# A change to a kernel

A Trainium2 kernel in Tile. Each change is traced through the code before it is run; then its result is given, and at the end why.

## The inputs

From the reference program:

~~~python
D_MODEL = 1024
BATCH = 1
SEQ = 256
DEPTH = 2
DEC_BATCH = 8
DEC_SEQ = 1
PAST_LEN = 256
PAGE_SIZE = 128
HEAD_DIM = 64
MIX_WIDTH = D_MODEL
A_HEADS = (MIX_WIDTH // 2) // HEAD_DIM
A_WIDTH = A_HEADS * HEAD_DIM
B_WIDTH = MIX_WIDTH - A_WIDTH
B_GROUPS = 4
B_GROUP_DIM = B_WIDTH // B_GROUPS
CHUNK = 128
MOBA_BLOCK = 256
MOBA_TOPK = 3
ROPE_THETA = 500000.0
ROPE_DIMS = HEAD_DIM // 4
C_HEADS = (MIX_WIDTH // 2) // HEAD_DIM
C_WIDTH = C_HEADS * HEAD_DIM
D_WIDTH = MIX_WIDTH - C_WIDTH
POOL_WINDOWS = (2, 4, 8, 16)
POOL_GROUPS = len(POOL_WINDOWS)
POOL_GROUP_DIM = D_WIDTH // POOL_GROUPS
POOL_STATE = max(POOL_WINDOWS) - 1
Q_BLOCK = 128
D_FF = ((8 * D_MODEL // 3 + 255) // 256) * 256
CONV_W = 3
EPS = 1e-6
kernel_name = "moba_gmlp_stickbreaking_pool_convffn_step"
~~~

The reference program's inputs, by name, type and shape:

~~~text
x_prompt: float32 [1, 256, 1024]
x_sample: float32 [8, 1, 1024]
cache_l0_kv: float32 [20, 128, 2, 8, 64]
cache_l1_kv: float32 [20, 128, 2, 8, 64]
page_table: int32 [8, 2]
state_l1_pool: float32 [8, 15, 512]
state_ffn_conv: float32 [2, 8, 2, 2816]
l0_norm: float32 [1024]
l0_w_in: float32 [1024, 2560]
l0_sgu_gain: float32 [512]
l0_sgu_w: float32 [4, 128, 128]
l0_sgu_b: float32 [4, 128]
l0_w_out: float32 [1024, 1024]
l1_norm: float32 [1024]
l1_w_in: float32 [1024, 2048]
l1_pool_w: float32 [4, 128, 128]
l1_pool_scale: float32 [512]
l1_w_out: float32 [1024, 1024]
ffn_norm: float32 [2, 1024]
ffn_w_gate: float32 [2, 1024, 2816]
ffn_w_up: float32 [2, 1024, 2816]
ffn_conv_w: float32 [2, 3, 2816]
ffn_conv_b: float32 [2, 2816]
ffn_w_down: float32 [2, 2816, 1024]
final_norm: float32 [1024]
~~~

## The kernel

This version passes the check below.

~~~python
from contextlib import ExitStack
import numpy as np
import concourse.bass as bass
import concourse.tile as tile
from concourse import mybir
from concourse._compat import with_exitstack
F32 = mybir.dt.float32
F32R = mybir.dt.float32r
BF16 = mybir.dt.bfloat16
I32 = mybir.dt.int32
AF = mybir.ActivationFunctionType
ALU = mybir.AluOpType
AX = mybir.AxisListType
PSUM = bass.MemoryType.PSUM
P = 128
D = 1024
KD = D // P
SEQ = 256
NS = 8
T = SEQ + NS
HD = 64
NH = 8
PAST = 256
PAGE = 128
NPG = PAST // PAGE
NPHYS = 20
DFF = 2816
NF = DFF // P
EPS = 1e-6
MMB = 4
JN = 5
KQ = 5
PINM = 8
SQL = 2
XD = (1, 2, 4, 8)
WARM = 8
YD = ((0, 1), (1, 3), (3, 5), (5, 7), (7, 8))
SC0 = 9
SGL = 6
GG = 16
GM = 12
GV = 13.5
GN = 16.1
SQK = 5
STR = 7
SSO = 9.5
STP = 12
GT = 17
GA = 17.5
VP = 17
SAV = 18
AVS = 18.5
MSK = 4.5
KL = 0
VL = 9
SQ = 4
SMO = -0.5
VL1 = 4
SQ1 = 4.5
ZQ0 = 5
ZQ1 = 1
ZC = 1
PM = 13
ZSS = 4.75
ZSC = 6
ZSA = 13
ZSO = 14.75
NA = 4
NB_ = 0.5
NEG = -1e30
SCALE = HD ** -0.5
POOLW = (2, 4, 8, 16)
NST = 15
def _split_order(ms, ks, group):
    half = len(ks) // 2
    out = []
    head, rest = ms[:group], ms[group:]
    for part in (ks[:half], ks[half:]):
        for m in head:
            out += [(m, k) for k in part]
    for m in rest:
        out += [(m, k) for k in ks]
    return out
def _phases():
    k8 = list(range(KD))
    in0 = [(n, t) for n in ("q", "k", "bv", "bu", "v") for t in range(4)]
    q0 = [(m, k) for k in range(KQ) for m in in0[:4]] + [(m, k) for m in in0[:4] for k in range(KQ, KD)]
    in1 = [(n, t) for n in ("q", "k") for t in range(4)]
    in1 += [("u", t) for t in (3, 2, 1, 0)] + [("v", t) for t in range(4)]
    m8 = [("o", t) for t in range(8)]
    kb = [4, 5, 6, 7, 0, 1, 2, 3]
    ff = [(n, j) for j in range(NF) for n in ("g", "u")]
    kf = list(range(NF))
    ph = []
    for l, ins in enumerate((in0, in1)):
        ph.append((f"in{l}", _split_order(ins, k8, 4) if l else q0 + [(m, k) for m in in0[4:] for k in k8]))
        ph.append((f"out{l}", _split_order(m8, kb, 4)))
        ph.append((f"ff{l}", _split_order(ff, k8, 4)))
        ph.append((f"dn{l}", [(m, k) for m in m8 for k in kf]))
    return ph
_PHASES = _phases()
_NB = sum(len(o) for _, o in _PHASES)
C8 = 6
_CHUNKS = [8] * C8 + [16] * ((_NB - 8 * C8) // 16)
assert sum(_CHUNKS) == _NB
_COLS = {"in0": {"q": 0, "k": 4, "v": 8, "bu": 12, "bv": 16}, "in1": {"q": 0, "k": 4, "v": 8, "u": 12}}
def _pack_weights(w_in0, w_out0, w_in1, w_out1, gate, up, down):
    def blocks(w):
        kt, mt = w.shape[0] // P, w.shape[1] // P
        return w.reshape(kt, P, mt, P).transpose(2, 0, 1, 3).reshape(mt * kt, P, P), kt
    mats = {"in0": w_in0, "out0": w_out0, "in1": w_in1, "out1": w_out1}
    for l in range(2):
        mats[f"g{l}"], mats[f"u{l}"], mats[f"dn{l}"] = gate[l], up[l], down[l]
    base, kts, parts, n = {}, {}, [], 0
    for name, w in mats.items():
        b, kts[name] = blocks(w)
        base[name] = n
        parts.append(b)
        n += b.shape[0]
    allb = np.concatenate(parts)
    idx = []
    for ph, order in _PHASES:
        for (n_, t), k in order:
            if ph in _COLS:
                name, m = ph, _COLS[ph][n_] + t
            elif ph.startswith("ff"):
                name, m = n_ + ph[2], t
            else:
                name, m = ph, t
            idx.append(base[name] + m * kts[name] + k)
    out, o = [], 0
    for c in _CHUNKS:
        out.append(allb[np.array(idx[o:o + c])].transpose(1, 0, 2).reshape(-1))
        o += c
    return np.concatenate(out)
_VEC = {}
def _vec_layout():
    o = 0
    for n, w in (("n1", 8), ("f0", 8), ("f1", 8), ("fin", 8), ("sg", 4), ("ps", 4),
                 ("cw", 2 * 3 * NF), ("cb", 2 * NF), ("w00", 4), ("b00", 4)):
        _VEC[n] = (o, w)
        o += w
    return o
_NVEC = _vec_layout()
_CST = {}
def _consts():
    f = np.float32
    parts = []
    def add(name, a):
        full = np.zeros((P, a.shape[1]), f)
        full[: a.shape[0]] = a
        _CST[name] = (sum(x.shape[1] for x in parts), a.shape[1])
        parts.append(full)
    half = 8
    inv = (f(500000.0) ** (-(np.arange(half, dtype=f) * f(2.0) / f(16)))).astype(f)
    pos = np.concatenate([np.arange(SEQ), np.full(NS, PAST)]).astype(f)
    ang = (pos[None, :] * inv[:, None]).astype(f)
    c, s = np.cos(ang.astype(np.float64)).astype(f), np.sin(ang.astype(np.float64)).astype(f)
    C, S = np.ones((P, T), f), np.zeros((P, T), f)
    for b in (0, 64):
        C[b:b + 8], C[b + 8:b + 16] = c, c
        S[b:b + 8], S[b + 8:b + 16] = -s, s
    r = np.arange(P)
    global _ROPE
    _ROPE = np.ascontiguousarray(np.concatenate([C, S], 1))
    add("ident", np.eye(P, dtype=f))
    add("negU", -(r[:, None] >= r[None, :]).astype(f))
    add("m0", np.where(r[None, :] > r[:, None], f(NEG), f(0)).astype(f))
    add("m1", np.where(r[:, None] >= r[None, :], f(NEG), f(0)).astype(f))
    g32, h32 = r // 32, r % 32
    used = (h32 < 2 * NS)[:, None]
    ts = np.arange(4 * NS)[None, :]
    add("sm", (used & (g32[:, None] == ts // NS) & (h32[:, None] // 2 == ts % NS)).astype(f))
    add("hs", (used & (h32[:, None] % 2 == r[None, :] // HD)).astype(f))
    add("icnt", np.concatenate([np.tile((f(1) / np.minimum(np.arange(16) + 1, w).astype(f))[None, :], (P, 1)) for w in POOLW], 1))
    return np.ascontiguousarray(np.concatenate(parts, 1))
_CST_ARR = _consts()
_INS = [
    ("w", (_NB * P * P,)), ("x", (P, KD + KD * T)), ("vec", (P, _NVEC)), ("cst", _CST_ARR.shape), ("rope", (P, 2 * T)),
    ("kt0", (NPHYS, P, 512)), ("vp0", (NPHYS, P, 512)), ("kt1", (NPHYS, P, 512)), ("vp1", (NPHYS, P, 512)),
    ("cstate", (P, 2 * NF * 2 * NS)), ("pstate", (P, 4 * NS * NST)),
    ("sguw", (P, 512)), ("sgub", (P, 512)), ("poolw", (P, 512)),
]
_OUTS = [
    ("y", (KD, P, T)), ("k0", (P, 4, T)), ("v0", (P, 4, T)), ("bvn", (P, 4, NS)),
    ("k1", (P, 4, T)), ("v1", (P, 4, T)), ("poolp", (P, 4, NST)), ("pools", (P, 4, NS, NST)),
    ("cv0", (P, NF, 10)), ("cv1", (P, NF, 10)), ("cs0", (P, NF, NS)), ("cs1", (P, NF, NS)),
]
@with_exitstack
def tile_decoder_step(ctx: ExitStack, tc: tile.TileContext, a):
    nc = tc.nc
    v, s, g, pe = nc.vector, nc.scalar, nc.gpsimd, nc.tensor
    con = ctx.enter_context(tc.tile_pool(name="con", bufs=1))
    rawp = ctx.enter_context(tc.tile_pool(name="rawp", bufs=3))
    wsp = ctx.enter_context(tc.tile_pool(name="wsp", bufs=4))
    up = ctx.enter_context(tc.tile_pool(name="up", bufs=24))
    pp = ctx.enter_context(tc.tile_pool(name="pp", bufs=4))
    sm = ctx.enter_context(tc.tile_pool(name="sm", bufs=3))
    psm = ctx.enter_context(tc.tile_pool(name="psm", bufs=8, space=PSUM))
    def f4(name, shape=(P, 4, T), dt=F32):
        return up.tile(list(shape), dt, tag="u", name=name)
    def mv(name):
        return [f4(f"{name}_{x}", dt=F32R) for x in "hl"]
    def hl(tiles, k):
        return tiles[k // 4][0][:, k % 4, :], tiles[k // 4][1][:, k % 4, :]
    def at(name):
        return psm.tile([P, 512], F32, tag="at", name=name)
    XG = con.tile([P, KD + KD * T], F32, name="XG")
    GAIN = XG[:, :KD]
    X = XG[:, KD:].rearrange("p (m t) -> p m t", t=T)
    VEC = con.tile([P, _NVEC], F32, name="VEC")
    CST = con.tile([P, _CST_ARR.shape[1]], F32, name="CST")
    PT = con.tile([1, NS * NPG], I32, name="PT")
    CSTATE = con.tile([P, 2, NF, 2, NS], F32, name="CSTATE")
    C0 = con.tile([P, 2, NF, NS], F32, name="C0")
    PALL = con.tile([P, 4, NS, 16], F32, name="PALL")
    def vec(n):
        o, w = _VEC[n]
        return VEC[:, o:o + w]
    def cst(n):
        o, w = _CST[n]
        return CST[:, o:o + w]
    chunk_of, off = {}, 0
    coff = []
    for ci, c in enumerate(_CHUNKS):
        coff.append(off)
        for t in range(off // 8, (off + c) // 8):
            chunk_of[t] = ci
        off += c
    NT = _NB // 8
    raws, splits = {}, {}
    def raw(ci):
        if ci not in raws:
            n = _CHUNKS[ci] * P
            r = rawp.tile([P, n], F32, tag="raw", name=f"raw{ci}")
            o = coff[ci] * P * P
            src = a["w"][o:o + P * n].rearrange("(p f) -> p f", p=P)
            raws[ci] = r
            if ci == 0:
                return lambda c, e: nc.sync.dma_start(r[:, c * P:e * P], src[:, c * P:e * P])
            nc.sync.dma_start(r, src)
        return raws[ci]
    LOOK = 3
    pos = [0]
    def split(t):
        for tt in range(len(splits), min(t + (LOOK if pos[0] else 0), NT - 1) + 1):
            ci = chunk_of[tt]
            for c in range(ci, min(ci + 3, len(_CHUNKS))):
                raw(c)
            o = (tt * 8 - coff[ci]) * P
            src = raws[ci][:, o:o + 8 * P]
            h = wsp.tile([P, 8 * P], F32R, tag="wh", name=f"wh{tt}")
            l = wsp.tile([P, 8 * P], F32R, tag="wl", name=f"wl{tt}")
            splits[tt] = (h, l)
            if tt == 0:
                def piece(c, e, h=h, l=l, src=src):
                    c, e = c * P, e * P
                    tc.keep_in_program_order(v.tensor_copy(h[:, c:e], src[:, c:e]))
                    tc.keep_in_program_order(v.tensor_tensor(l[:, c:e], src[:, c:e], h[:, c:e].bitcast(F32), ALU.subtract))
                return piece
            s.activation(h, src, AF.Copy)
            v.tensor_tensor(l, src, h.bitcast(F32), ALU.subtract)
        return splits[t]
    def run(order, rhs, evac, hooks=None):
        hooks = sorted((hooks or {}).items())
        n = 0
        seen, left, ps = {}, {}, {}
        for m, k in order:
            left[m] = left.get(m, 0) + 1
        for m, k in order:
            i = pos[0]
            pos[0] += 1
            h, l = split(i // 8)
            c = (i % 8) * P
            if m not in ps:
                ps[m] = psm.tile([P, 512], F32, tag="at", name=f"mm{i}")
                first = True
            else:
                first = False
            left[m] -= 1
            o = ps[m][:, :T]
            xh, xl = rhs(m, k)
            pe.matmul(o, h[:, c:c + P], xh, start=first, stop=False)
            pe.matmul(o, h[:, c:c + P], xl, start=False, stop=False)
            pe.matmul(o, l[:, c:c + P], xh, start=False, stop=left[m] == 0)
            if left[m] == 0:
                evac(m, o)
            n += 1
            while hooks and n >= 8 * (hooks[0][0] + 1):
                for f in hooks.pop(0)[1]:
                    f()
    orders = dict(_PHASES)
    CS = f4("ropecs", (P, 2, T))
    xcut = [0] + [KD + e * T for e in XD]
    for b, e in zip(xcut, xcut[1:]):
        nc.scalar.dma_start(XG[:, b:e], a["x"][:, b:e])
    part = raw(0)
    part(0, 2)
    part(2, 4)
    part(4, 8)
    raw(1)
    raw(2)
    s.preload_act_table_set("natural_log_exp_and_others")
    warm = con.tile([P, 512], BF16, name="warm")
    v.memset(warm, 1.0)
    pw = at("warm")
    for i in range(WARM):
        tc.keep_in_program_order(pe.matmul(pw, warm[:, :P], warm, start=i == 0, stop=i == WARM - 1))
    def late(dst, src):
        tc.keep_in_program_order(nc.sync.dma_start(dst, src))
    ident = cst("ident")
    ones = con.tile([P, P], F32, name="ones")
    v.memset(ones, 1.0)
    nones = con.tile([P, P], F32, name="nones")
    v.memset(nones, -1.0)
    epst = con.tile([P, 1], F32, name="epst")
    v.memset(epst, EPS)
    def operand_tile(dst, m, src, gain, pin=False):
        h, l = dst[0][:, m % 4, :], dst[1][:, m % 4, :]
        i = s.activation(h, src, AF.Copy, scale=gain)
        j = v.scalar_tensor_tensor(l, src, gain, h.bitcast(F32), ALU.mult, ALU.subtract)
        if pin:
            tc.keep_in_program_order(i)
            tc.keep_in_program_order(j)
    class Norm:
        def __init__(self, name, two=False):
            self.name, self.two, self.last = name, two, []
            self.acc = None
        def add(self, m, pin=False):
            q = sm.tile([P, T], F32, tag="sq", name=f"sq_{self.name}{m}")
            i = s.activation(q, X[:, m, :], AF.Square)
            if pin:
                tc.keep_in_program_order(i)
            if m == KD - 1 and self.two:
                self.last.append(q)
            elif self.acc is None:
                self.acc = q
            elif m == 1:
                n = sm.tile([P, T], F32, tag="acc", name=f"acc_{self.name}", bufs=2)
                g.tensor_tensor(n, self.acc, q, ALU.add)
                self.acc = n
            else:
                g.tensor_tensor(self.acc, self.acc, q, ALU.add)
        def finish(self):
            return rstd_of([self.acc] + self.last, 1.0 / D, self.name)
    def rstd_of(parts, scale, name):
        p = at(f"ns_{name}")
        for i, x in enumerate(parts):
            pe.matmul(p[:, :T], ones, x, start=i == 0, stop=i == len(parts) - 1)
        R = sm.tile([P, T], F32, tag="R", name=f"R_{name}", bufs=2)
        s.activation(R, p[:, :T], AF.Ln, bias=epst, scale=scale)
        s.activation(R, R, AF.Exp, scale=-0.5)
        return R
    def halves(h, l, src):
        s.activation(h, src, AF.Copy)
        v.tensor_tensor(l, src, h.bitcast(F32), ALU.subtract)
    regs = []
    def page_list(cache, name):
        tiles, todo = [], []
        def load(i):
            if len(regs) <= i:
                regs.append(nc.sync.value_load(PT[0:1, i:i + 1], min_val=0, max_val=NPHYS - 1))
            if i % NPG == 0:
                tiles.append(f4(f"{name}_{i}", (P, NPG, 512)))
            late(tiles[i // NPG][:, i % NPG, :], cache[bass.ds(regs[i], 1), :, :].rearrange("o p f -> (o p) f"))
        return tiles, [lambda i=i: load(i) for i in range(NS * NPG)]
    def drip_of(todo, n):
        def f():
            for _ in range(min(n, len(todo))):
                todo.pop(0)()
        return f
    def sample_q(q4, name):
        qz = f4(f"qz_{name}", (P, 4, NS, 32))
        g.memset(qz, 0.0)
        flat = qz.rearrange("p t s c -> p t (s c)")
        for c in range(2):
            b = 64 * c
            v.tensor_copy(flat[b:b + 64, :, c::34], q4[b:b + 64, :, SEQ:T])
        return qz
    def sample_score(ps, qz, kt, seqs):
        for sq in seqs:
            for t in range(4):
                pe.matmul(ps[32 * t:32 * t + 32, :PAST].rearrange("p (g k) -> p g k", g=NPG), qz[:, t, sq, :],
                          kt[sq][:, :, t * P:(t + 1) * P], start=sq == 0, stop=sq == NS - 1, skip_group_check=True)
    def to_pz(src, fn):
        for pg in range(NPG):
            s.activation(PZ[:, pg, :, 0:NH].rearrange("p s (t c) -> p t s c", c=2),
                         src[:, pg * P:(pg + 1) * P].rearrange("p (t x) -> p t x", x=32)[:, :, :2 * NS].rearrange("p t (s c) -> p t s c", c=2), fn)
    def sample_av(msk, pz, vtiles, gr, name):
        pv = at(f"pv_{name}{gr}")
        for pg in range(NPG):
            for j in range(4):
                sq = 4 * gr + j
                mm = pe.matmul(pv[32 * j:32 * j + 32, :], pz[:, pg, sq, :], vtiles[sq][:, pg, :],
                               start=pg == 0, stop=pg == NPG - 1)
                if gr or pg or j:
                    tc.keep_in_program_order(mm)
        s.activation(msk[:, gr], pv, AF.Copy)
    def sample_av_of(st, pz, vtiles, gr, name):
        return lambda: sample_av(st["msk"], pz, vtiles, gr, name)
    def sample_out(msk, name):
        out = []
        for gr in range(2):
            po = at(f"po_{name}{gr}")
            for t in range(4):
                pe.transpose(po[:, 126 * t:126 * t + P], msk[:, gr, t * P:(t + 1) * P], ident)
            for c in range(2):
                out.append((64 * c, 4 * gr, po[64 * c:64 * c + 64, c::32].rearrange("p (t s) -> p t s", s=4)))
        return out
    PZ = con.tile([P, NPG, NS, 32], F32, name="PZ")
    g.memset(PZ, 0.0)
    def v_pair(vt, src, t, name):
        p = at(f"vtp_{name}{t}")
        for kb in range(2):
            pe.transpose(p[:, kb * P:(kb + 1) * P], src[:, kb * P:(kb + 1) * P], ident)
        s.activation(vt[:, :, t * P:(t + 1) * P], p[:, :2 * P].rearrange("p (b d) -> p b d", b=2), AF.Copy)
    def av(name, vt, w, cat):
        pavs = [at(f"pav{name}_{t}") for t in range(4)]
        for t, pav in enumerate(pavs):
            for hh in range(2):
                o, h = pav[64 * hh:64 * hh + 64, :SEQ], 2 * t + hh
                m1 = pe.matmul(o, vt[:, 0, h * HD:(h + 1) * HD], w[t][:, hh, :SEQ], start=True, stop=False)
                if h:
                    tc.keep_in_program_order(m1)
                tc.keep_in_program_order(pe.matmul(o[:, P:], vt[:, 1, h * HD:(h + 1) * HD], w[t][:, hh, SEQ:], start=False, stop=True))
        for t, pav in enumerate(pavs):
            halves(cat[0][:, t, :SEQ], cat[1][:, t, :SEQ], pav[:, :SEQ])
    def gelu_set():
        tc.keep_in_program_order(s.preload_act_table_set("gelu_apprx_tanh_and_others"))
    def lnexp():
        tc.keep_in_program_order(s.preload_act_table_set("natural_log_exp_and_others"))
    class Hooks(dict):
        def at(self, n, f, *args):
            self.setdefault(n, []).append(lambda: f(*args))
    def conv_prep(l):
        cw = vec("cw")
        w = lambda i: cw[:, (l * 3 + i) * NF:(l * 3 + i + 1) * NF].unsqueeze(2).to_broadcast([P, NF, NS])
        t = sm.tile([P, NF, NS], F32, tag="cprep", name=f"cprep{l}", bufs=1)
        g.tensor_tensor(C0[:, l], CSTATE[:, l, :, 0, :], w(0), ALU.mult)
        g.tensor_tensor(t, CSTATE[:, l, :, 1, :], w(1), ALU.mult)
        g.tensor_tensor(C0[:, l], C0[:, l], t, ALU.add)
        nc.sync.dma_start(a[f"cs{l}"], CSTATE[:, l, :, 1, :])
    def ffn(l, xg, R, down_evac, hooks=None):
        cw, cb = vec("cw"), vec("cb")
        wc = lambda i, j: cw[:, (l * 3 + i) * NF + j:(l * 3 + i) * NF + j + 1]
        cvo = sm.tile([P, NF, 10], F32, tag="cvo", name=f"cvo{l}", bufs=1)
        act = [mv(f"a{l}_{i}") for i in range((NF + 3) // 4)]
        xn = [mv(f"xn{l}{i}") for i in range(2)]
        gain = vec(f"f{l}")
        half = {}
        def normalise(m):
            z = sm.tile([P, T], F32, tag="rz", name=f"xr{l}{m}", bufs=2)
            g.tensor_tensor(z, X[:, m, :], R, ALU.mult)
            operand_tile(xn[m // 4], m, z, gain[:, m:m + 1])
        def evac(m, o):
            n, j = m
            if n == "g":
                wk = f4(f"wk{l}_{j}", (P, 2, T))
                C = wk[:, 0, :]
                if j < JN:
                    G = wk[:, 1, :]
                    v.tensor_tensor(G, o, R, ALU.mult)
                else:
                    G = o
                s.activation(C, G, AF.Identity, scale=wc(2, j), bias=cb[:, l * NF + j:l * NF + j + 1])
                v.scalar_tensor_tensor(C[:, 1:SEQ], G[:, 0:SEQ - 1], wc(1, j), C[:, 1:SEQ], ALU.mult, ALU.add)
                v.scalar_tensor_tensor(C[:, 2:SEQ], G[:, 0:SEQ - 2], wc(0, j), C[:, 2:SEQ], ALU.mult, ALU.add)
                v.tensor_tensor(C[:, SEQ:T], C[:, SEQ:T], C0[:, l, j, :], ALU.add)
                s.activation(cvo[:, j, :], G[:, SEQ - 2:T], AF.Copy)
                s.activation(C, C, AF.Gelu_apprx_tanh)
                half[j] = wk
            else:
                wk = half.pop(j)
                C, A = wk[:, 0, :], wk[:, 1, :]
                if j < JN:
                    v.tensor_tensor(A, o, R, ALU.mult)
                    g.tensor_tensor(A, A, C, ALU.mult)
                else:
                    v.tensor_tensor(A, o, C, ALU.mult)
                halves(*hl(act, j), A)
        hk = Hooks()
        for m in range(KD):
            hk.at(NA + NB_ * m, normalise, m)
        run(orders[f"ff{l}"], lambda m, k: hl(xg if m[1] < JN else xn, k), evac, hk)
        nc.sync.dma_start(a[f"cv{l}"], cvo)
        lnexp()
        run(orders[f"dn{l}"], lambda m, k: hl(act, k), down_evac, hooks)
    def residual(gain, name, operand=True):
        xg = [mv(f"xg_{name}{i}") for i in range(2)] if operand else None
        nrm = Norm(name, not operand)
        def evac(m, o):
            m = m[1]
            v.tensor_tensor(X[:, m, :], X[:, m, :], o, ALU.add)
            if operand:
                operand_tile(xg[m // 4], m, X[:, m, :], gain[:, m:m + 1])
            nrm.add(m)
            if not operand:
                s.activation(X[:, m, :], X[:, m, :], AF.Copy, scale=gain[:, m:m + 1])
        return xg, nrm, evac
    def pick(xg):
        return lambda m, k: hl(xg, k)
    def sub(ph, names):
        return [(m, k) for m, k in orders[ph] if m[0] in names]
    xg = [mv(f"xg_0{i}") for i in range(2)]
    nrm = Norm("n0", True)
    piece = split(0)
    pieces = [(0, 2), (2, 4), (4, 8)]
    for m in range(KD):
        if pieces:
            piece(*pieces.pop(0))
        operand_tile(xg[m // 4], m, X[:, m, :], GAIN[:, m:m + 1], pin=m < PINM)
        if m >= SQL:
            nrm.add(m - SQL, pin=m < PINM)
    for m in range(KD - SQL, KD):
        nrm.add(m)
    raw(3)
    late(CS, a["rope"].rearrange("p (c t) -> p c t", c=2))
    split(1)
    raw(4)
    late(VEC, a["vec"])
    late(PT, a["pt"])
    late(CST, a["cst"])
    R = nrm.finish()
    rope = f4("rope")
    v.tensor_tensor(rope[:, 0, :], CS[:, 0, :], R, ALU.mult)
    v.scalar_tensor_tensor(rope[:, 2, :], CS[:, 1, :], SCALE, R, ALU.mult, ALU.mult)
    v.tensor_tensor(rope[:, 1, :], CS[:, 1, :], R, ALU.mult)
    maskb0 = con.tile([P, 384], BF16, name="maskb0")
    maskb1 = con.tile([P, 384], BF16, name="maskb1")
    identb = con.tile([P, P], BF16, name="identb")
    def two(x):
        return x.rearrange("p (b k) -> p b k", k=P)[:, 0:3:2, :]
    def masks():
        tc.keep_in_program_order(v.tensor_copy(maskb0[:, 0:P], cst("m0")))
        v.tensor_copy(maskb0[:, SEQ:384], cst("m0"))
        v.tensor_copy(maskb1[:, 0:P], cst("m1"))
        v.tensor_copy(maskb1[:, SEQ:384], cst("m1"))
        v.tensor_copy(identb, ident)
    q4, k4, v4 = f4("q4"), f4("k4"), f4("v4")
    bv4, bu4 = f4("bv4"), f4("bu4")
    shuf = [(i ^ 8) if i < 16 else i for i in range(32)]
    def in0_evac(m, o):
        n, t = m
        if n in "qk":
            d = (q4 if n == "q" else k4)[:, t, :]
            z = sm.tile([P, T], F32, tag="rz", name=f"rz_{n}{t}", bufs=2)
            v.stream_shuffle(z, o, shuf)
            if n == "q":
                v.scalar_tensor_tensor(d, o, SCALE, rope[:, 0, :], ALU.mult, ALU.mult)
            else:
                v.tensor_tensor(d, o, rope[:, 0, :], ALU.mult)
            g.tensor_tensor(z, z, rope[:, 2 if n == "q" else 1, :], ALU.mult)
            v.tensor_tensor(d, d, z, ALU.add)
        else:
            v.tensor_tensor({"v": v4, "bv": bv4, "bu": bu4}[n][:, t, :], o, R, ALU.mult)
    ktiles, kload = page_list(a["kt0"], "K0")
    vtiles, vload = page_list(a["vp0"], "V0")
    st0 = {}
    vt = f4("vt0", (P, 2, 512))
    catA, catB = mv("catA0"), mv("catB0")
    def heads(t):
        return [(q4[b:b + 64, t, :], k4[b:b + 64, t, :]) for b in (0, 64)]
    def s_qk(t):
        pss, hd = [at(f"S0_{2 * t + i}") for i in range(4)], heads(t) + heads(t + 1)
        for ps in pss:
            pe.matmul(two(ps), identb, two(maskb0), start=True, stop=False, skip_group_check=True)
        for x in (0, 2):
            for ps, (qh, kh) in list(zip(pss, hd))[x:x + 2]:
                tc.keep_in_program_order(pe.matmul(ps[:, 0:P], qh[:, 0:P], kh[:, 0:P], start=False, stop=False, skip_group_check=True))
            for ps, (qh, kh) in list(zip(pss, hd))[x:x + 2]:
                tc.keep_in_program_order(pe.matmul(ps[:, P:384], qh[:, P:SEQ], kh[:, 0:SEQ], start=False, stop=True, skip_group_check=True))
        for i, ps in enumerate(pss):
            s_soft(2 * t + i, ps)
    def s_soft(h, ps):
        st = sm.tile([P, 4], F32, tag="st", name=f"st0_{h}")
        v.tensor_reduce(st[:, 0:1], ps[:, 0:P], AX.X, ALU.max, negate=True)
        v.tensor_reduce(st[:, 1:2], ps[:, P:384], AX.X, ALU.max, negate=True)
        pr = pp.tile([P, 384], F32, tag="p", name=f"p0_{h}")
        s.activation(pr[:, 0:P], ps[:, 0:P], AF.Exp, bias=st[:, 0:1], accum_out=st[:, 2:3])
        s.activation(pr[:, P:384], ps[:, P:384], AF.Exp, bias=st[:, 1:2], accum_out=st[:, 3:4])
        v.reciprocal(st[:, 2:4], st[:, 2:4])
        s.activation(pr[:, 0:P], pr[:, 0:P], AF.Copy, scale=st[:, 2:3])
        s.activation(pr[:, P:384], pr[:, P:384], AF.Copy, scale=st[:, 3:4])
        st0["p", h] = pr
    def s_tr(h):
        pr = st0.pop(("p", h))
        if h % 2 == 0:
            st0["pT", h // 2] = f4(f"pT0_{h // 2}", (P, 2, 384))
        pt = at(f"pt0_{h}")
        for i in range(3):
            pe.transpose(pt[:, i * P:(i + 1) * P], pr[:, i * P:(i + 1) * P], ident)
        s.activation(st0["pT", h // 2][:, h % 2, :], pt[:, :384], AF.Copy)
    def s_av():
        av("0", vt, [st0.pop(("pT", t)) for t in range(4)], catA)
    L1 = PAST + 1
    def sm_soft():
        own = sm.tile([P, 4, 32], F32, tag="own", name="own", bufs=1)
        g.memset(own, 0.0)
        for c in range(2):
            b = 64 * c
            v.tensor_tensor(own[b:b + 64, :, c:2 * NS:2], q4[b:b + 64, :, SEQ:T], k4[b:b + 64, :, SEQ:T], ALU.mult)
        pS = st0["sc"]
        for t in range(4):
            pe.matmul(pS[32 * t:32 * t + 32, PAST:L1], own[:, t, :], ones[:, 0:1], start=True, stop=True, skip_group_check=True)
        st = sm.tile([P, 2], F32, tag="sts", name="sts", bufs=1)
        v.tensor_reduce(st[:, 0:1], pS[:, :L1], AX.X, ALU.max, negate=True)
        pr = pp.tile([P, L1], F32, tag="p", name="psamp")
        s.activation(pr, pS[:, :L1], AF.Exp, bias=st[:, 0:1], accum_out=st[:, 1:2])
        v.reciprocal(st[:, 1:2], st[:, 1:2])
        v.tensor_scalar(pr, pr, st[:, 1:2], None, ALU.mult)
        ow = sm.tile([P, 4 * NS], F32, tag="ow", name="ow", bufs=1)
        v.tensor_scalar(ow, cst("sm"), pr[:, PAST:L1], None, ALU.mult)
        st0["ps"], st0["ow"] = pr, ow
    def sm_tr():
        pr = st0["ps"]
        pP = at("pP")
        for pg in range(NPG):
            pe.transpose(pP[:, pg * P:(pg + 1) * P], pr[:, pg * P:(pg + 1) * P], ident)
        to_pz(pP, AF.Copy)
        pO = at("pO")
        pe.matmul(pO[:, :4 * NS], cst("hs"), st0["ow"], start=True, stop=True)
        ob = sm.tile([P, 4, NS], F32, tag="ob", name="ob", bufs=1)
        s.activation(ob, pO[:, :4 * NS].rearrange("p (t s) -> p t s", s=NS), AF.Copy)
        st0["ob"] = ob
        st0["msk"] = f4("msk0", (P, 2, 512))
    def sm_out():
        osam = sm.tile([P, 4, NS], F32, tag="osam", name="osam", bufs=1)
        v.tensor_tensor(osam, st0["ob"], v4[:, :, SEQ:T], ALU.mult)
        for b, q, po in sample_out(st0["msk"], "l0"):
            o = osam[b:b + 64, :, q:q + 4]
            v.tensor_tensor(o, o, po, ALU.add)
        halves(catA[0][:, :, SEQ:T], catA[1][:, :, SEQ:T], osam)
    sguc = f4("sguc", (P, 2, 4, P))
    def sgu_load():
        late(sguc[:, 0], a["sguw"].rearrange("p (g t) -> p g t", t=P))
        late(sguc[:, 1], a["sgub"].rearrange("p (g t) -> p g t", t=P))
        tril = sm.tile([P, P], F32, tag="tril", name="tril", bufs=1)
        v.tensor_scalar(tril, cst("m0"), 0.0, None, ALU.is_lt)
        v.tensor_tensor(tril, tril, ident, ALU.add)
        g.tensor_tensor(sguc[:, 0], sguc[:, 0], tril.unsqueeze(1).to_broadcast([P, 4, P]), ALU.mult)
    def sum4(e, t4, name):
        acc = sm.tile([P, T], F32, tag="acc", name=name, bufs=2)
        e.tensor_tensor(acc, t4[:, 0, :], t4[:, 1, :], ALU.add)
        e.tensor_tensor(acc, acc, t4[:, 2, :], ALU.add)
        e.tensor_tensor(acc, acc, t4[:, 3, :], ALU.add)
        return acc
    SUM1, SUM2 = v, g
    def gm_mean():
        s.activation(bv4, bv4, AF.Gelu_apprx_tanh)
        st0["acc"] = sum4(SUM1, bv4, "bsum")
    def gm_var():
        pmu = at("pmu")
        pe.matmul(pmu[:, :T], ones, st0["acc"], start=True, stop=True)
        mu = sm.tile([P, T], F32, tag="sq", name="mu")
        s.activation(mu, pmu[:, :T], AF.Copy, scale=1.0 / 512)
        v.tensor_tensor(bv4, bv4, mu.unsqueeze(1).to_broadcast([P, 4, T]), ALU.subtract)
        sq4 = f4("sq4")
        s.activation(sq4, bv4, AF.Square)
        st0["acc"] = sum4(SUM2, sq4, "bsq")
    def gm_norm():
        lnexp()
        Rb = rstd_of([st0["acc"]], 1.0 / 512, "sgu")
        for t in range(4):
            v.scalar_tensor_tensor(bv4[:, t, :], bv4[:, t, :], vec("sg")[:, t:t + 1], Rb, ALU.mult, ALU.mult)
        nc.sync.dma_start(a["bvn"], bv4[:, :, SEQ:T])
        st0["vgt"] = f4("vgt", (P, 2, 512))
    def gm_tr(t):
        v_pair(st0["vgt"], bv4[:, t, :], t, "sgu")
    def gm_gate(t):
        pf = at(f"pf{t}")
        for c in range(2):
            pe.matmul(pf[:, c * P:(c + 1) * P], st0["vgt"][:, c, t * P:(t + 1) * P], sguc[:, 0, t, :], start=True, stop=True)
        v.tensor_tensor(bv4[:, t, :SEQ].rearrange("p (c t) -> p c t", c=2), pf[:, :SEQ].rearrange("p (c t) -> p c t", c=2),
                        sguc[:, 1, t, :].unsqueeze(1).to_broadcast([P, 2, P]), ALU.add)
        g.tensor_scalar(bv4[:, t, SEQ:T], bv4[:, t, SEQ:T], vec("w00")[:, t:t + 1], vec("b00")[:, t:t + 1], ALU.mult, ALU.add)
        g.tensor_tensor(bu4[:, t, :], bu4[:, t, :], bv4[:, t, :], ALU.mult)
        halves(catB[0][:, t, :], catB[1][:, t, :], bu4[:, t, :])
    def gm_gelu():
        s.activation(bu4, bu4, AF.Gelu_apprx_tanh)
    hk = Hooks()
    for n in range(8):
        hk.at(KL + n, drip_of(kload, 2))
        hk.at(VL + n, drip_of(vload, 2))
    def sm_q():
        st0["qz"] = sample_q(q4, "l0")
    def sm_score():
        st0["sc"] = at("sc0")
        sample_score(st0["sc"], st0["qz"], ktiles, range(NS))
    hk.at(SQ, sm_q)
    hk.at(SC0, sm_score)
    hk.at(SGL, sgu_load)
    hk.at(MSK, masks)
    hk.at(GG, gm_gelu)
    hk.at(GM, gm_mean)
    hk.at(GV, gm_var)
    hk.at(GN, gm_norm)
    for t in (0, 2):
        hk.at(SQK + t + 1, s_qk, t)
    for h in range(NH):
        hk.at(STR + h // 2, s_tr, h)
    hk.at(SSO, sm_soft)
    hk.at(STP, sm_tr)
    hk.at(17, lambda: nc.sync.dma_start(a["k0"], k4))
    for t in range(4):
        hk.at(GT, gm_tr, t)
        hk.at(GA, gm_gate, t)
    for t in range(3):
        hk.at(VP + t, lambda t=t: v_pair(vt, v4[:, t, :], t, "v0"))
    hk.at(AVS, sample_av_of(st0, PZ, vtiles, 0, "l0"))
    hk.at(AVS, sample_av_of(st0, PZ, vtiles, 1, "l0"))
    run(orders["in0"], pick(xg), in0_evac, hk)
    nc.sync.dma_start(a["v0"], v4)
    hk = Hooks()
    hk.at(-0.5, lambda: v_pair(vt, v4[:, 3, :], 3, "v0"))
    hk.at(SMO, sm_out)
    hk.at(0, s_av)
    late(CSTATE, a["cstate"].rearrange("p (l j i s) -> p l j i s", l=2, j=NF, i=2))
    for l in range(2):
        conv_prep(l)
    xg, nrm, evac = residual(vec("f0"), "f0")
    run(orders["out0"], pick([catA, catB]), evac, hk)
    R = nrm.finish()
    gelu_set()
    xg1, nrm1, evac = residual(vec("n1"), "n1")
    ktiles, kload = page_list(a["kt1"], "K1")
    vtiles, vload = page_list(a["vp1"], "V1")
    hk = Hooks()
    for n in range(8):
        hk.at(n, drip_of(kload, 2))
    ffn(0, xg, R, evac, hk)
    late(PALL[:, :, :, 0:NST], a["pstate"].rearrange("p (g s i) -> p g s i", g=4, s=NS))
    xg, R = xg1, nrm1.finish()
    q4, k4, v4 = f4("q4b"), f4("k4b"), f4("v4b")
    vt = f4("vt1", (P, 2, 512))
    catA, catB = mv("catA1"), mv("catB1")
    pw = f4("pw", (P, 4, P))
    late(pw, a["poolw"].rearrange("p (g d) -> p g d", d=P))
    plp = sm.tile([P, 4, NST], F32, tag="plp", name="plp", bufs=1)
    icnt = cst("icnt").rearrange("p (g i) -> p g i", g=4)
    st1 = {}
    negU = con.tile([P, P], F32R, name="negU")
    v.tensor_copy(negU, cst("negU"))
    nonesr = con.tile([P, P], F32R, name="nonesr")
    v.tensor_copy(nonesr, nones)
    def softplus(e, z):
        s.activation(e, z, AF.Abs)
        s.activation(e, e, AF.Exp, scale=-1.0)
        s.activation(e, e, AF.Ln, bias=1.0)
        v.scalar_tensor_tensor(e, z, 0.0, e, ALU.max, ALU.add)
    def z_qk(t):
        pss = [at(f"Z1_{2 * t + i}") for i in range(4)]
        hd = [(q4[b:b + 64, u, :], k4[b:b + 64, u, :]) for u in (t, t + 1) for b in (0, 64)]
        for ps in pss:
            pe.matmul(two(ps), identb, two(maskb1), start=True, stop=False, skip_group_check=True)
        for x in (0, 2):
            for ps, (qh, kh) in list(zip(pss, hd))[x:x + 2]:
                tc.keep_in_program_order(pe.matmul(ps[:, 0:SEQ], kh[:, 0:P], qh[:, 0:SEQ], start=False, stop=False, skip_group_check=True))
            for ps, (qh, kh) in list(zip(pss, hd))[x:x + 2]:
                tc.keep_in_program_order(pe.matmul(ps[:, SEQ:384], kh[:, P:SEQ], qh[:, P:SEQ], start=False, stop=False, skip_group_check=True))
        for i, ps in enumerate(pss):
            L = pp.tile([P, 384], F32, tag="p", name=f"L1_{2 * t + i}")
            softplus(L, ps[:, :384])
            st1["z", 2 * t + i] = (ps, L)
    def z_cum(h):
        ps, L = st1.pop(("z", h))
        if h % 2 == 0:
            st1["w", h // 2] = f4(f"w1_{h // 2}", (P, 2, 384))
        lh = pp.tile([P, 384], F32R, tag="ph", name=f"Lh_{h}", bufs=2)
        ll = pp.tile([P, 384], F32R, tag="pl", name=f"Ll_{h}", bufs=2)
        halves(lh, ll, L)
        for x in (lh, ll):
            pe.matmul(ps[:, 0:384], negU, x, start=False, stop=False, skip_group_check=True)
            pe.matmul(ps[:, P:SEQ], nonesr, x[:, SEQ:384], start=False, stop=x is ll, skip_group_check=True)
        s.activation(st1["w", h // 2][:, h % 2, :], ps[:, :384], AF.Exp)
    def z_av():
        av("1", vt, [st1.pop(("w", t)) for t in range(4)], catA)
    def zs_score():
        ps = at("sc1")
        sample_score(ps, sample_q(q4, "l1"), ktiles, range(NS))
        z = st1["zs"] = pp.tile([P, PAST], F32, tag="p", name="zs")
        s.activation(z, ps[:, :PAST], AF.Copy)
    def zs_soft():
        z = st1["zs"]
        pc = at("pc")
        for pg in range(NPG):
            pe.matmul(pc[:, pg * P:(pg + 1) * P], z[:, pg * P:(pg + 1) * P], ident, start=pg == 0, stop=False, skip_group_check=True)
        L = pp.tile([P, PAST], F32, tag="p", name="L1s")
        softplus(L, pc[:, :PAST])
        st1["Ls"] = pc, L
    def zs_cum():
        pc, L = st1["Ls"]
        pe.matmul(pc[:, :PAST], cst("negU"), L, start=False, stop=False, skip_group_check=True)
        pe.matmul(pc[:, :P], nones, L[:, P:PAST], start=False, stop=True, skip_group_check=True)
        to_pz(pc, AF.Exp)
        st1["msk"] = f4("msk1", (P, 2, 512))
    def zs_out():
        osam = sm.tile([P, 4, NS], F32, tag="osam", name="osam1", bufs=1)
        for b, q, po in sample_out(st1["msk"], "l1"):
            v.tensor_copy(osam[b:b + 64, :, q:q + 4], po)
        halves(catA[0][:, :, SEQ:T], catA[1][:, :, SEQ:T], osam)
    def pool_sum(t, o):
        W = POOLW[t]
        PW = 16
        wk = f4(f"pool{t}", (P, 816))
        U, A, B = wk[:, 0:272], wk[:, 272:544], wk[:, 544:816]
        for z in (U, A, B):
            g.memset(z[:, 0:PW], 0.0)
        v.tensor_tensor(U[:, PW:], o[:, :SEQ], R[:, :SEQ], ALU.mult)
        v.tensor_tensor(PALL[:, t, :, NST], o[:, SEQ:T], R[:, SEQ:T], ALU.mult)
        g.tensor_copy(plp[:, t, :], U[:, PW + SEQ - NST:])
        src, w, bufs = U, 1, [A, B]
        while w < W:
            d = bufs.pop(0)
            bufs.append(d)
            v.tensor_tensor(d[:, PW:], src[:, PW:], src[:, PW - w:272 - w], ALU.add)
            src = d
            w *= 2
        pl = sm.tile([P, T], F32, tag="rz", name=f"pl{t}", bufs=2)
        v.scalar_tensor_tensor(pl[:, :SEQ], src[:, PW:], 1.0 / W, U[:, PW:], ALU.mult, ALU.subtract)
        hd = sm.tile([P, 16], F32, tag="hd", name=f"hd{t}", bufs=2)
        v.tensor_tensor(hd[:, :W], src[:, PW:PW + W], icnt[:, t, :W], ALU.mult)
        v.tensor_tensor(pl[:, :W], hd[:, :W], U[:, PW:PW + W], ALU.subtract)
        ss = sm.tile([P, NS], F32, tag="ss", name=f"ss{t}", bufs=2)
        v.tensor_reduce(ss, PALL[:, t, :, 16 - W:16], AX.X, ALU.add)
        v.scalar_tensor_tensor(pl[:, SEQ:T], ss, 1.0 / W, PALL[:, t, :, NST], ALU.mult, ALU.subtract)
        st1["pl", t] = pl
    def pool_mix(t):
        pm = at(f"pm{t}")
        pe.matmul(pm[:, :T], pw[:, t, :], st1.pop(("pl", t)), start=True, stop=True)
        hh, ll = catB[0][:, t, :], catB[1][:, t, :]
        gs = vec("ps")[:, t:t + 1]
        s.activation(hh, pm[:, :T], AF.Copy, scale=gs)
        v.scalar_tensor_tensor(ll, pm[:, :T], gs, hh.bitcast(F32), ALU.mult, ALU.subtract)
    def in1_evac(m, o):
        n, t = m
        if n == "q":
            v.scalar_tensor_tensor(q4[:, t, :], o, SCALE, R, ALU.mult, ALU.mult)
        elif n == "u":
            pool_sum(t, o)
        else:
            v.tensor_tensor((k4 if n == "k" else v4)[:, t, :], o, R, ALU.mult)
    hk = Hooks()
    for n in range(8):
        hk.at(VL1 + n, drip_of(vload, 2))
    hk.at(SQ1, zs_score)
    for t in (0, 2):
        hk.at(ZQ0 + 2 * ZQ1 * t + 1, z_qk, t)
        for h in range(2 * t, 2 * t + 4):
            hk.at(ZQ0 + ZQ1 * h + ZC + 1, z_cum, h)
    hk.at(8, lambda: nc.sync.dma_start(a["k1"], k4))
    for t in range(4):
        hk.at(PM - t, pool_mix, t)
    for t in range(3):
        hk.at(13 + t, lambda t=t: v_pair(vt, v4[:, t, :], t, "v1"))
    hk.at(ZSS, zs_soft)
    hk.at(ZSC, zs_cum)
    for gr in range(2):
        hk.at(ZSA + 1, sample_av_of(st1, PZ, vtiles, gr, "l1"))
    hk.at(ZSO, zs_out)
    run(orders["in1"], pick(xg), in1_evac, hk)
    nc.sync.dma_start(a["v1"], v4)
    hk = Hooks()
    hk.at(-0.5, lambda: v_pair(vt, v4[:, 3, :], 3, "v1"))
    hk.at(0, z_av)
    nc.sync.dma_start(a["poolp"], plp)
    nc.sync.dma_start(a["pools"], PALL[:, :, :, 1:16])
    xg, nrm, evac = residual(vec("f1"), "f1")
    run(orders["out1"], pick([catA, catB]), evac, hk)
    R = nrm.finish()
    gelu_set()
    _, nrm, evac = residual(vec("fin"), "fin", operand=False)
    ffn(1, xg, R, evac)
    R = nrm.finish()
    for i, (m, e) in enumerate(YD):
        x = X[:, m:e, :]
        v.tensor_tensor(x, x, R.unsqueeze(1).to_broadcast([P, e - m, T]), ALU.mult)
        (s if i % 2 else nc.sync).dma_start(a["y"][m:e].rearrange("m p t -> p m t"), x)
def _lay(inp):
    f = {n: np.asarray(x) for n, x in inp.items()}
    x = np.concatenate([f["x_prompt"].reshape(SEQ, D), f["x_sample"].reshape(NS, D)])
    col = lambda w: w.reshape(-1, P).T
    kt = lambda c: c[:, :, 0].reshape(NPHYS, P, 4, P).transpose(0, 3, 2, 1).reshape(NPHYS, P, 512)
    vecs = {"n1": col(f["l1_norm"]), "f0": col(f["ffn_norm"][0]), "f1": col(f["ffn_norm"][1]),
            "fin": col(f["final_norm"]), "sg": col(f["l0_sgu_gain"]), "ps": col(f["l1_pool_scale"]),
            "cw": col(f["ffn_conv_w"].reshape(-1)), "cb": col(f["ffn_conv_b"].reshape(-1)),
            "w00": np.tile(f["l0_sgu_w"][:, 0, 0][None, :], (P, 1)), "b00": np.tile(f["l0_sgu_b"][:, 0][None, :], (P, 1))}
    return {
        "w": _pack_weights(f["l0_w_in"], f["l0_w_out"], f["l1_w_in"], f["l1_w_out"], f["ffn_w_gate"], f["ffn_w_up"], f["ffn_w_down"]),
        "x": np.concatenate([col(f["l0_norm"]), x.T.reshape(KD, P, T).transpose(1, 0, 2).reshape(P, KD * T)], 1),
        "vec": np.concatenate([vecs[n] for n in _VEC], 1),
        "cst": _CST_ARR,
        "rope": _ROPE,
        "kt0": kt(f["cache_l0_kv"]), "vp0": f["cache_l0_kv"][:, :, 1].reshape(NPHYS, P, 512),
        "kt1": kt(f["cache_l1_kv"]), "vp1": f["cache_l1_kv"][:, :, 1].reshape(NPHYS, P, 512),
        "pt": f["page_table"].reshape(1, NS * NPG),
        "cstate": f["state_ffn_conv"].reshape(2, NS, 2, NF, P).transpose(4, 0, 3, 2, 1).reshape(P, -1),
        "pstate": f["state_l1_pool"].reshape(NS, NST, 4, P).transpose(3, 2, 0, 1).reshape(P, -1),
        "sguw": f["l0_sgu_w"].transpose(2, 0, 1).reshape(P, 512),
        "sgub": np.tile(f["l0_sgu_b"].reshape(1, 512), (P, 1)),
        "poolw": f["l1_pool_w"].transpose(1, 0, 2).reshape(P, 512),
    }
def kernel(**inputs):
    import concourse.bacc as _bacc
    from concourse.bass_utils import run_bass_kernel_spmd as _run
    nc = _bacc.Bacc("TRN2", target_bir_lowering=False, num_devices=1)
    lay = _lay(inputs)
    arrays, aps = {}, {}
    for n, arr in lay.items():
        arr = np.ascontiguousarray(arr)
        arrays["in_" + n] = arr
        aps[n] = nc.dram_tensor("in_" + n, arr.shape, mybir.dt.from_np(arr.dtype), kind="ExternalInput").ap()
    for n, shape in _OUTS:
        aps[n] = nc.dram_tensor("out_" + n, shape, F32, kind="ExternalOutput").ap()
    with tile.TileContext(nc, schedule_with_timeline_sim=True) as tc:
        tile_decoder_step(tc, aps)
    r = _run(nc, [arrays], core_ids=[0])
    o = {n: np.asarray(r.results[0]["out_" + n]) for n, _ in _OUTS}
    y = o["y"].transpose(2, 0, 1).reshape(T, D)
    def kv(k, w):
        st = np.stack([o[k].transpose(2, 1, 0).reshape(T, NH, HD), o[w].transpose(2, 1, 0).reshape(T, NH, HD)], 1)
        return st[None, :SEQ], st[SEQ:, None]
    kv0p, kv0s = kv("k0", "v0")
    kv1p, kv1s = kv("k1", "v1")
    bvn = o["bvn"].transpose(2, 1, 0).reshape(NS, 1, 512)
    poolp = o["poolp"].transpose(2, 1, 0).reshape(1, NST, 512)
    pools = o["pools"].transpose(2, 3, 1, 0).reshape(NS, NST, 512)
    cvp, cvs = [], []
    for l in range(2):
        cv = o[f"cv{l}"].transpose(2, 1, 0).reshape(10, DFF)
        cs = o[f"cs{l}"].transpose(2, 1, 0).reshape(NS, DFF)
        cvp.append(cv[None, 0:2])
        cvs.append(np.stack([cs, cv[2:10]], 1))
    out = (y[None, :SEQ], y[SEQ:, None], kv0p, kv0s, bvn, kv1p, kv1s, poolp, pools, np.stack(cvp), np.stack(cvs))
    return tuple(np.ascontiguousarray(z) for z in out)
~~~

## The check

Each version is built for the chip and then run in the instruction-level simulator with its race detector on. The run must end, and the outputs must be finite and agree with the reference within bounds. A version can fail by a data race, a semaphore race, a deadlock, NaN or inf, wrong values, a read of memory that it has not written, or a refusal by the build. The simulator fills memory that was never written with NaN and refuses most reads of bytes that still belong to an earlier tile. Tile gives a tile its slot at its first write; tiles of one tag take their slots in the order in which the code first writes them, while other ready work may be reordered; a deadlock over slots is found when the kernel is built.

## Change 1, to the kernel above

~~~diff
--- before.py
+++ after.py
@@ -196,7 +196,8 @@
     up = ctx.enter_context(tc.tile_pool(name="up", bufs=24))
     pp = ctx.enter_context(tc.tile_pool(name="pp", bufs=4))
     sm = ctx.enter_context(tc.tile_pool(name="sm", bufs=3))
-    psm = ctx.enter_context(tc.tile_pool(name="psm", bufs=8, space=PSUM))
+    psm = ctx.enter_context(tc.tile_pool(name="psm", bufs=MMB, space=PSUM))
+    psa = ctx.enter_context(tc.tile_pool(name="psa", bufs=8 - MMB, space=PSUM))
     def f4(name, shape=(P, 4, T), dt=F32):
         return up.tile(list(shape), dt, tag="u", name=name)
     def mv(name):
@@ -204,7 +205,7 @@
     def hl(tiles, k):
         return tiles[k // 4][0][:, k % 4, :], tiles[k // 4][1][:, k % 4, :]
     def at(name):
-        return psm.tile([P, 512], F32, tag="at", name=name)
+        return psa.tile([P, 512], F32, tag="at", name=name)
     XG = con.tile([P, KD + KD * T], F32, name="XG")
     GAIN = XG[:, :KD]
     X = XG[:, KD:].rearrange("p (m t) -> p m t", t=T)
@@ -273,7 +274,7 @@
             h, l = split(i // 8)
             c = (i % 8) * P
             if m not in ps:
-                ps[m] = psm.tile([P, 512], F32, tag="at", name=f"mm{i}")
+                ps[m] = psm.tile([P, 512], F32, tag="mm", name=f"mm{i}")
                 first = True
             else:
                 first = False
~~~

### Trace

1. Hunks in order.
   - Pools: `psm` drops from 8 buffers to `MMB` = 4. A new PSUM pool `psa` has `8 - MMB` = 4.
   - `at(name)`: every helper tile (scores, transposes, norms, pool mixing) moves to `psa`, tag "at".
   - `run`: the weight accumulators `mm{i}` stay in `psm` under tag "mm".

2. Space and names. Each tile is 512 fp32 = 2 KiB, one bank. 4 + 4 = 8 banks, which is all of PSUM and no more. Both pools are entered before first use, and `at` sees `psa`. Separate tiles still occupy separate banks, so `start` flags clear only their own bank. This closes as legal.

3. Do the accumulators fit in four? `_split_order(..., 4)` opens four heads for the first half of k, then returns to them. `q0` also opens four over `KQ` = 5. The fifth tile is written only after `left[m] == 0` for the first and its `evac`. The evacuators read `o` without needing another mm tile. Four suffice.

4. Layer 0 attention. `s_qk(0)` at hook 6 opens S0_0..3, exactly four. At hook 8, `s_qk(2)` opens S0_4..7, then `s_tr(2)` wants pt0_2. Can S0_4 be released? Its exps write p0_4, whose slot comes from p0_0, already transposed at hook 7. So S0_4 frees, pt0_2 is written, p0_2 is released and p0_6 can proceed. S0_5 and pt0_3 do the same for p0_7. No cycle.

5. Other layer 0 users. `sample_out` holds two po tiles; `av` holds four pavs, whose `halves` need no further bank; `sm_tr` uses pP and pO. Each frees without a later "at" tile. Closed.

6. Layer 1, hook 6. Insertion order puts `z_qk(0)` before `zs_cum`. pc is live since 4.75, so Z1_3 lacks a bank until `zs_cum` ends. Does `zs_cum` need Z1_3? It reads L1s, written earlier, and writes pc and PZ; its matmuls are not pinned. It can run ahead, so pc frees. L1_3 takes L1s's slot once those matmuls finish. Closed.

7. Hook 10 (n = 88). Key 10 lists, by insertion, the load drip, `z_cum` for h = 3 (5+3+1+1), `z_qk(2)` (5+4+1), then `pool_mix(3)` (`PM - t` = 10). After `z_cum(3)` the first four Z tiles are done. `z_qk(2)` writes Z1_4..Z1_7 and takes all four "at" banks. Each stays live, since `st1["z", 2 * t + i] = (ps, L)` hands it on to `z_cum`.

8. `pool_mix(3)` does `pm = at(f"pm{t}")` followed by the matmul into pm3. It is the fifth "at" tile, so it waits for one of Z1_4..7. The earliest release is in `z_cum(4)` at hook 11, whose last read is `s.activation(st1["w", h // 2][:, h % 2, :], ps[:, :384], AF.Exp)`. Could `z_cum(4)` simply overtake `pool_mix(3)`?

9. Its output is w1_2, an `f4` tile of tag "u", first written at hook 11. `pool_mix(3)` writes `s.activation(hh, pm[:, :T], ...)` with hh in `catB[0]`, and ll in `catB[1]`. catB1_h and catB1_l are also tag "u" (`mv` calls `f4`). Nothing writes them earlier: the u tiles go in order 3, 2, 1, 0, and the mix of 3 comes first (hook 10, then 2 at 11, 1 at 12, 0 at 13). So catB1_h precedes w1_2 in the first-write order of tag "u", and w1_2 may not get its slot before it.

10. The ring:
    - first write of w1_2 waits for the first write of catB1_h;
    - that reads pm3, whose matmul waits for an "at" bank;
    - every bank is held by Z1_4..7;
    - Z1_4 and Z1_5 end with exps into w1_2, Z1_6 and Z1_7 with exps into w1_3, later still in tag "u".
    
    Free "u" slots do not help, because the order binds. Swapping h = 4 and h = 5 does not help, since both write w1_2.

11. Was this ring absent with eight shared banks? There Z1_4..7 use four and up to four remain for mm tiles and pm3. mm tiles ahead of pm3 are evacuated independently of it, so pm3 finds a bank. The split removes that slack. The input waits (`st1["pl", 3]` from n = 72) are met and break nothing.

12. Weighing. Banks, flags and data ordering hold; no stale or unwritten read arises from the rename. The slot cycle of step 10 follows from the two tag orders and not from timing, so it holds on every schedule and is found while building, before values are produced. The forecast is a deadlock over slots at pm3 against Z1_4..7.

Verdict before the run: it deadlocks (chance of passing: 8 in 100).

### Result

The version deadlocked.

~~~text
DeadlockException: Deadlock detected!
Tile pl1_4613 (needed by I-4620, InstTensorScalarPtr from kernel.py::826) is waiting for a slot of tag 'rz' of pool 'sm' (bufs=2); all of that tag's slots are held by pl2_4554, pl3_4492.
Tile pm3_4669 (needed by I-4670, InstMatmult from kernel.py::830) is waiting for a slot of tag 'at' of pool 'psa' (bufs=4); all of that tag's slots are held by Z1_4_4633, Z1_5_4634, Z1_6_4635, Z1_7_4636.
Tile mm872_4899 (needed by I-4900, InstMatmult from kernel.py::284) is waiting for a slot of tag 'mm' of pool 'psm' (bufs=4); all of that tag's slots are held by mm840_4679, mm848_4741, mm856_4786, mm864_4834.
Tile wh113_4953 (needed by I-4955, InstActivation from kernel.py::262) is waiting for a slot of tag 'wh' of pool 'wsp' (bufs=4); all of that tag's slots are held by wh109_4737, wh110_4782, wh111_4830, wh112_4895.
Tile raw62_5015 (needed by I-5016, InstDMACopy from kernel.py::242) is waiting for a slot of tag 'raw' of pool 'rawp' (bufs=3); all of that tag's slots are held by raw59_4673, raw60_4780, raw61_4893.
If the tiles on a line above must be live at the same time, raise bufs= for their tag or give some of them another tag.
  line 915, in kernel: with tile.TileContext(nc, schedule_with_timeline_sim=True) as tc:
~~~

## Trying a fix

Steps 7 to 10 found this fault: pm3 waits in tag 'at' of psa behind Z1_4 to Z1_7, while w1_2 must follow catB1_h in tag "u". The waits of pl1, mm872, wh113 and raw62 lie downstream. Registering pool_mix before the z_qk loop gives pm3 its bank first.

~~~diff
--- before.py
+++ after.py
@@ -845,4 +845,6 @@
         hk.at(VL1 + n, drip_of(vload, 2))
     hk.at(SQ1, zs_score)
+    for t in range(4):
+        hk.at(PM - t, pool_mix, t)
     for t in (0, 2):
         hk.at(ZQ0 + 2 * ZQ1 * t + 1, z_qk, t)
@@ -850,6 +852,4 @@
             hk.at(ZQ0 + ZQ1 * h + ZC + 1, z_cum, h)
     hk.at(8, lambda: nc.sync.dma_start(a["k1"], k4))
-    for t in range(4):
-        hk.at(PM - t, pool_mix, t)
     for t in range(3):
         hk.at(13 + t, lambda t=t: v_pair(vt, v4[:, t, :], t, "v1"))
~~~

At key 10, pm3 now precedes Z1_4 and can take a bank freed by z_cum(0). It fills catB1 without needing Z1_4 to Z1_7. At key 11, pm2 may wait for z_cum(4), but catB1 is already placed, so w1_2 does not wait for pm2. The first-write order of tag "u" stays the same and no tile is added. The remaining risk is a later slot ring that this one hid; the recount of vtp, pv, po and pav finds none. Chance of passing: 86 in 100.

The patched version passed the check.

The run confirms that with `pool_mix` registered before the `z_qk` loop the build finishes and the outputs agree; the patched version was not run on a chip. The patch cures the fault for the check and keeps both pools. It gives up only the old order at equal keys: pm3 is placed before Z1_4, and pm2 may still wait for a bank that `z_cum(4)` frees. The one run tested both hunks together.

## Why change 1 failed

The deciding rule is the stated one: tiles of one tag get their slots in the code's order of first writes. It binds in "u" even where slots are free, and in `at` it lets the order of registration at key 10 decide which tile takes a bank first. Before the change, eight shared banks left room for pm3 beside the four Z1 tiles, so that order did no harm.

On a chip. The build stops while the instructions are being ordered, so no program exists and nothing reaches a chip.

The trace in hindsight. The forecast was right, and steps 7 to 10 decided it. Recounted: 8 × 11 = 88, `z_cum(4)` at 5+4+1+1 = 11, and the mixes at 10, 11, 12, 13. The result also settles the doubts of steps 4 and 6: scheduling got past the S0 tiles, and past Z1_3 waiting on pc, since Z1_4 to Z1_7 were placed. The "u" edge rests on the order rule, because the message prints no line for that tag. The pass fits it without testing that edge alone: the patch leaves the order in "u" as it was and breaks the ring at the bank, by placing pm3 before Z1_4.

To carry over. When a shared PSUM tag is split into smaller pools, look for a group that fills the new pool and is drained only by later hooks. Then check whether the drain's output tile stands, in its own tag, behind a tile whose first write needs one more bank of that pool.
